# A change to a kernel

A Trainium2 kernel in Tile. Each change is traced through the code before it is run; then its result is given, and at the end why.

## The reference

~~~python
import numpy as np
def setup_inputs():
    return {
        "x": np.random.randn(8192, 8192).astype(np.float32),
    }
def reference(x: np.ndarray) -> np.ndarray:
    return np.linalg.norm(x, ord=np.inf, axis=1)
import numpy as _np_drawn
_drawn = setup_inputs
def setup_inputs():
    _np_drawn.random.seed(28297910)
    return _drawn()
~~~

## The kernel

This version passes the check below.

~~~python
from contextlib import ExitStack
import concourse.bass as bass
import concourse.tile as tile
from concourse import bass_utils, mybir
from concourse.masks import make_identity
from concourse._compat import with_exitstack
COOLDOWN = (
    [[4096, 4096]] * 7
    + [[4096, 2048, 2048]]
    + [[2048, 2048, 2048, 2048]]
    + [[2048, 2048, 1536, 1280, 1280]]
)
@with_exitstack
def kernel_body(
    ctx: ExitStack,
    tc: tile.TileContext,
    x: bass.AP,
    out: bass.AP,
):
    nc = tc.nc
    P = 128
    n_rows, n_cols = x.shape
    assert n_rows % P == 0
    T = n_rows // P
    if n_cols == 8192 and T >= len(COOLDOWN):
        chunks = [[n_cols]] * (T - len(COOLDOWN)) + COOLDOWN
    else:
        chunks = [[n_cols]] * T
    x_t = x.rearrange("(t p) m -> t p m", p=P)
    pool = ctx.enter_context(tc.tile_pool(name="sbuf", bufs=5))
    single = ctx.enter_context(tc.tile_pool(name="single", bufs=1))
    psum_pool = ctx.enter_context(tc.tile_pool(name="psum", bufs=1, space=bass.MemoryType.PSUM))
    res = single.tile([P, T], mybir.dt.float32)
    maxch = max(len(c) for c in chunks)
    if maxch > 1:
        partial = single.tile([P, maxch], mybir.dt.float32)
    for t in range(T):
        ch = chunks[t]
        assert sum(ch) == n_cols
        xt = pool.tile([P, n_cols], x.dtype)
        off = 0
        for h, w in enumerate(ch):
            dst = res[:, t : t + 1] if len(ch) == 1 else partial[:, h : h + 1]
            nc.sync.dma_start(
                out=xt[:, off : off + w],
                in_=x_t[t, :, off : off + w],
            )
            nc.vector.tensor_reduce(
                out=dst,
                in_=xt[:, off : off + w],
                axis=mybir.AxisListType.X,
                op=mybir.AluOpType.max,
                apply_absolute_value=True,
            )
            off += w
        if len(ch) > 1:
            nc.vector.tensor_reduce(
                out=res[:, t : t + 1],
                in_=partial[:, : len(ch)],
                axis=mybir.AxisListType.X,
                op=mybir.AluOpType.max,
            )
    ident = single.tile([P, P], mybir.dt.float32)
    make_identity(nc, ident)
    res_t_psum = psum_pool.tile([T, P], mybir.dt.float32)
    nc.tensor.transpose(res_t_psum, res, ident)
    res_t = single.tile([T, P], mybir.dt.float32)
    nc.vector.tensor_copy(out=res_t, in_=res_t_psum)
    nc.sync.dma_start(out=out.rearrange("(t p) -> t p", p=P), in_=res_t)
_INS = ['x']
_OUTS = [((8192,), 'float32')]
def kernel(**inputs):
    import numpy as _np
    import concourse.bacc as _bacc
    import concourse.tile as _tile
    from concourse import mybir as _mybir
    from concourse.bass_utils import run_bass_kernel_spmd as _run
    nc = _bacc.Bacc("TRN2", target_bir_lowering=False, num_devices=1)
    arrays, args = {}, []
    for name in _INS:
        a = _np.ascontiguousarray(inputs[name])
        if a.dtype.kind in "iu":
            a = a.astype(_np.int64)
        arrays[f"in_{name}_dram"] = a
        args.append(nc.dram_tensor(f"in_{name}_dram", a.shape, _mybir.dt.from_np(a.dtype), kind="ExternalInput").ap())
    for i, (shape, dtype) in enumerate(_OUTS):
        dt = _mybir.dt.from_np(_np.dtype(dtype))
        args.append(nc.dram_tensor(f"out_{i}_dram", shape, dt, kind="ExternalOutput").ap())
    with _tile.TileContext(nc) as tc:
        kernel_body(tc, *args)
    r = _run(nc, [arrays], core_ids=[0])
    got = tuple(r.results[0][f"out_{i}_dram"] for i in range(len(_OUTS)))
    return got[0]
~~~

## The check

Each version is built for the chip and then run in the instruction-level simulator with its race detector on. The run must end, and the outputs must be finite and agree with the reference within bounds. A version can fail by a data race, a semaphore race, a deadlock, NaN or inf, wrong values, a read of memory that it has not written, or a refusal by the build. The simulator fills memory that was never written with NaN and refuses most reads of bytes that still belong to an earlier tile. Tile gives a tile its slot at its first write; tiles of one tag take their slots in the order in which the code first writes them, while other ready work may be reordered; a deadlock over slots is found when the kernel is built.

## Change 1, to the kernel above

~~~diff
--- before.py
+++ after.py
@@ -1,15 +1,36 @@
 from contextlib import ExitStack
 import concourse.bass as bass
 import concourse.tile as tile
-from concourse import bass_utils, mybir
+from concourse import mybir
 from concourse.masks import make_identity
 from concourse._compat import with_exitstack
-COOLDOWN = (
-    [[4096, 4096]] * 7
-    + [[4096, 2048, 2048]]
-    + [[2048, 2048, 2048, 2048]]
-    + [[2048, 2048, 1536, 1280, 1280]]
-)
+P = 128
+R = 2
+RING = 3 * 16384
+PAD = 32
+LOAD = (1.1775e-3, 0.075)
+REDUCE = (1.0417e-3, 0.060)
+FIRST = 640
+GRAIN = 64
+def tail_pieces(n_cols, big):
+    slack = 0.0
+    lag = REDUCE[0] * FIRST + REDUCE[1]
+    rows = []
+    while True:
+        left, row = n_cols, []
+        while left:
+            w = FIRST if not rows and not row else int((lag + slack - REDUCE[1]) / REDUCE[0])
+            w = max(GRAIN, w // GRAIN * GRAIN)
+            if w >= left:
+                w = left
+            elif 2 * w > left:
+                w = (left // 2 + GRAIN - 1) // GRAIN * GRAIN
+            row.append(w)
+            left -= w
+            slack += (LOAD[0] - REDUCE[0]) * w + LOAD[1] - REDUCE[1]
+        rows.append(row[::-1])
+        if (lag + slack - REDUCE[1]) / REDUCE[0] > big:
+            return rows[::-1]
 @with_exitstack
 def kernel_body(
     ctx: ExitStack,
@@ -18,55 +39,87 @@
     out: bass.AP,
 ):
     nc = tc.nc
-    P = 128
+    f32 = mybir.dt.float32
     n_rows, n_cols = x.shape
-    assert n_rows % P == 0
-    T = n_rows // P
-    if n_cols == 8192 and T >= len(COOLDOWN):
-        chunks = [[n_cols]] * (T - len(COOLDOWN)) + COOLDOWN
-    else:
-        chunks = [[n_cols]] * T
-    x_t = x.rearrange("(t p) m -> t p m", p=P)
-    pool = ctx.enter_context(tc.tile_pool(name="sbuf", bufs=5))
+    tail = tail_pieces(n_cols, R * n_cols)
+    n_all = n_rows // P
+    if (n_all - len(tail)) % R:
+        tail.insert(0, [n_cols])
+    n_big = (n_all - len(tail)) // R
+    n_tail = len(tail)
+    split = n_big * R * P
+    x_big = x[:split].rearrange("(t p r) m -> t p (r m)", p=P, r=R)
+    x_tail = x[split:].rearrange("(t p) m -> t p m", p=P)
+    out_tail = out[split:].rearrange("(t p) -> t p", p=P)
     single = ctx.enter_context(tc.tile_pool(name="single", bufs=1))
-    psum_pool = ctx.enter_context(tc.tile_pool(name="psum", bufs=1, space=bass.MemoryType.PSUM))
-    res = single.tile([P, T], mybir.dt.float32)
-    maxch = max(len(c) for c in chunks)
-    if maxch > 1:
-        partial = single.tile([P, maxch], mybir.dt.float32)
-    for t in range(T):
-        ch = chunks[t]
-        assert sum(ch) == n_cols
-        xt = pool.tile([P, n_cols], x.dtype)
-        off = 0
-        for h, w in enumerate(ch):
-            dst = res[:, t : t + 1] if len(ch) == 1 else partial[:, h : h + 1]
-            nc.sync.dma_start(
-                out=xt[:, off : off + w],
-                in_=x_t[t, :, off : off + w],
-            )
-            nc.vector.tensor_reduce(
-                out=dst,
-                in_=xt[:, off : off + w],
-                axis=mybir.AxisListType.X,
-                op=mybir.AluOpType.max,
-                apply_absolute_value=True,
-            )
-            off += w
-        if len(ch) > 1:
-            nc.vector.tensor_reduce(
-                out=res[:, t : t + 1],
-                in_=partial[:, : len(ch)],
-                axis=mybir.AxisListType.X,
-                op=mybir.AluOpType.max,
-            )
-    ident = single.tile([P, P], mybir.dt.float32)
+    psum_pool = ctx.enter_context(
+        tc.tile_pool(name="psum", bufs=1, space=bass.MemoryType.PSUM)
+    )
+    ring = single.tile([P, RING + PAD], f32)
+    ident = single.tile([P, P], f32)
+    res_big = single.tile([P, n_big, R], f32)
+    res_tail = single.tile([P, n_tail], f32)
     make_identity(nc, ident)
-    res_t_psum = psum_pool.tile([T, P], mybir.dt.float32)
-    nc.tensor.transpose(res_t_psum, res, ident)
-    res_t = single.tile([T, P], mybir.dt.float32)
-    nc.vector.tensor_copy(out=res_t, in_=res_t_psum)
-    nc.sync.dma_start(out=out.rearrange("(t p) -> t p", p=P), in_=res_t)
+    last = single.tile([P, 32], f32)
+    last_t = single.tile([P, 32], f32)
+    nc.vector.memset(last, 0.0)
+    head = 0
+    def room(w):
+        nonlocal head
+        if head + w > RING:
+            head = 0
+        at = head
+        head += w
+        return at
+    def absmax(dst, src):
+        nc.vector.tensor_reduce(
+            out=dst,
+            in_=src,
+            axis=mybir.AxisListType.X,
+            op=mybir.AluOpType.max,
+            apply_absolute_value=True,
+        )
+    for t in range(n_big):
+        at = room(R * n_cols)
+        buf = ring[:, at : at + R * n_cols]
+        nc.sync.dma_start(out=buf, in_=x_big[t])
+        absmax(res_big[:, t, :], buf.rearrange("p (r m) -> p r m", r=R))
+    def store_early():
+        line = single.tile([n_big, P, R], f32)
+        for r in range(R):
+            ps = psum_pool.tile([n_big, P], f32, name=f"ps{r}")
+            nc.tensor.transpose(ps, res_big[:, :, r], ident)
+            nc.scalar.copy(out=line[:, :, r], in_=ps)
+        nc.sync.dma_start(
+            out=out[:split].rearrange("(t q) -> t q", q=P * R),
+            in_=line.rearrange("t p r -> t (p r)"),
+        )
+        ps = psum_pool.tile([n_tail - 1, P], f32, name="ps_tail")
+        nc.tensor.transpose(ps, res_tail[:, : n_tail - 1], ident)
+        line_tail = single.tile([n_tail - 1, P], f32)
+        nc.scalar.copy(out=line_tail, in_=ps)
+        nc.sync.dma_start(out=out_tail[: n_tail - 1], in_=line_tail)
+    for t, widths in enumerate(tail):
+        n = len(widths)
+        spots = [room(w) for w in widths[:-1]]
+        spots.append(room(widths[-1] + n - 1))
+        end = spots[-1] + widths[-1]
+        col = 0
+        for i, (w, at) in enumerate(zip(widths, spots)):
+            nc.sync.dma_start(out=ring[:, at : at + w], in_=x_tail[t, :, col : col + w])
+            col += w
+        for i, (w, at) in enumerate(zip(widths, spots)):
+            if i < n - 1:
+                absmax(ring[:, end + i : end + i + 1], ring[:, at : at + w])
+            else:
+                dst = res_tail[:, t : t + 1] if t < n_tail - 1 else last[:, 0:1]
+                absmax(dst, ring[:, at : at + w + n - 1])
+    store_early()
+    nc.vector.transpose(out=last_t, in_=last)
+    nc.sync.dma_start(
+        out=out_tail[n_tail - 1].rearrange("(b k) -> b k", k=32),
+        in_=last_t.rearrange("(b c) k -> c b k", c=32)[0],
+    )
 _INS = ['x']
 _OUTS = [((8192,), 'float32')]
 def kernel(**inputs):
~~~

### Trace

1. Hunks in order.
   - `bass_utils` leaves one import; the one in `kernel` stays. `COOLDOWN` is replaced by constants and `tail_pieces`, which picks tail widths.
   - The five-slot pool becomes one tile, `ring` [128, 49184] f32. The new splits are `x_big`, `x_tail` and `out_tail`.
   - `res` becomes `res_big` [128, n_big, 2] and `res_tail`. `last`, `last_t`, `line` and `line_tail` are added.
   - PSUM tiles are `ps0`, `ps1` and `ps_tail`. Evacuation moves to ScalarE.
   - `partial` becomes cells behind the last piece in `ring`. The last row block goes out through a vector transpose.

2. `tail_pieces(8192, 16384)` by hand. The width test is 640 + S, where each piece adds about 0.1304·w + 14.4 to S.
   - First generated row: 640, 704, 832, 960, 1088, 1216, then 1408 (halving of 2752 rounded up to 64), then 1344. The sum is 8192 and S is about 1183.
   - Second: 1792, 2048, 2176, 2176. Third: 2944, 2624, 2624. Fourth: 4032, 4160.
   - Fifth to seventh: 4096, 4096. The test value is then about 8447.
   - Further rows are single 8192 pieces adding about 1082 each. The test reads 9529, 10611, 11694, 12776, 13858, 14941, 16023, 17105, so it ends at 15 rows. The margin around 16384 is hundreds of columns.
   - A rounding difference in one width would still leave a sum of 8192, because `left -= w` runs to zero.

3. Row counts: `n_all` = 64 and 64 − 15 = 49 is odd, so `tail.insert(0, [n_cols])` gives 16 tail rows. Then n_big = 24 and split = 24·256 = 6144. The remaining 2048 rows are 16·128, so every row is covered once.

4. Space per partition: ring 196736, ident 512, res_big 192, res_tail 64, last 128, last_t 128, line 1024, line_tail 512. The total is 199296 bytes. The Trainium skill gives about 208 KiB usable (212992), leaving about 13 KB even with small padding.

5. Big loop. `room(16384)` returns 0, 16384, 32768, then 32768+16384 has set head to 49152, and the fourth call wraps to 0. Trip 12 (t=12) takes 0, and t=23 takes 32768 and leaves head = 49152.
   - The load has 65536-byte rows on both sides, shape [128, 16384], matching `t p (r m)`, since r and m are contiguous in DRAM.
   - Does the load at t=3 overwrite unread data from t=0? Both name `ring`, with overlapping slices. The DMA write follows the vector read in program order, so the tile's access history gives it a WAR wait. Being one tile needs no slot release, so no slot deadlock can arise from it.

6. The big reduce reads [128, 2, 8192] and writes `res_big[:, t, :]`, [128, 2]. The X axis is the innermost, so entry (p, t, r) is row 256t + 2p + r.

7. Tail ring positions, starting from head 49152.
   - Nine single rows take 0, 8192, 16384, 24576, 32768, 40960, 0, 8192, 16384, leaving head = 24576.
   - [4096, 4096]: 24576, then `room(4097)` = 28672, head 32769, end 32768. Next: 32769 and 36865, end 40961, head 40962.
   - Third pair: 40962, head 45058. 45058 + 4097 = 49155 > 49152, so it wraps to 0, with end 4096 and head 4097. The first piece stays at 40962 to 45058, disjoint from it.
   - [4160, 4032]: 4097 and 8257, end 12289, head 12290.
   - [2624, 2624, 2944]: 12290, 14914, 17538, end 20482, head 20484.
   - [2176, 2176, 2048, 1792]: 20484, 22660, 24836, 26884, end 28676, head 28679.
   - Last: 28679, 30023, 31431, 32647, 33735, 34695, 35527, 36231, end 36871, head 36878.
   No access passes 49152, and the pad is never touched.

8. Are the cells behind the last piece written before they are read? For the last row, i = 0..6 write 36871 to 36877. The final reduce reads `ring[:, 36231 : 36231+640+7]`, ending at 36878. The DMA fills 36231 to 36871, and the seven reduces fill the rest. Each write is a vector write followed by a vector read. The Trainium skill says such a same-engine read needs a semaphore, and the overlapping slices in one tile make it a tracked RAW. Taking absolute values of maxima again changes nothing.
   Older cells such as 32768 are later covered by the last row's load at 32647 to 33735. That load comes after their reading reduce and overlaps its slice, so it is a WAR of the kind in step 5.

9. `res_tail` columns 0..14 are written and column 15 never is. Does anything read column 15? The transpose takes `res_tail[:, : n_tail - 1]`, so no.

10. PE work in `store_early`. Inputs are `res_big[:, :, r]`, [128, 24] with step 2, and an fp32 identity; the outputs are [24, 128] fp32, 512 bytes in a bank. Three names use at most three of eight banks. If they shared a tag instead, each copy precedes the next transpose's first write, so slots would free in order. These transposes accumulate nothing.
    `nc.scalar.copy` reads PSUM and writes SBUF, which is legal for ScalarE. `line[:, :, 0]` and `line[:, :, 1]` fill all 256 columns before the store. `line` row t, column 2p + r matches `(t q)`. The tail store is [15, 128] on both sides.

11. Last block: `last` is zeroed in full, then column 0 is written by the final reduce, a tracked WAW. The vector transpose works in 32×32 blocks: `last_t[32b + c, k] = last[32b + k, c]`. Row 32b therefore holds values 32b..32b+31.
    The store takes `"(b c) k -> c b k"` at c = 0, so dim 0 steps 32 partitions with count 4 and the inner step is 1. The one-row-step rule is for compute engines. For DMA the skill's warning concerns partition steps in later dims, and here the partition step is in dim 0. Destination b·32 + k agrees. No NaN enters, thanks to the memset.

12. DRAM output ranges are 0..6143, 6144..8063 and 8064..8191: disjoint and complete. `make_identity` writes `ident` before the transposes read it.

13. Forecast: no fault was found. The riskiest new access is the final reduce over piece plus partial cells, closed by `spots.append(room(widths[-1] + n - 1))`, which keeps them contiguous and within the ring. Some residue remains on the builder's acceptance of the partition-strided store and the fp32 vector transpose. A pass is expected.

Verdict before the run: it passes the check (chance of passing: 88 in 100).

### Result

The version passed the check. It also gave the right result on a Trainium2 chip.

## Why change 1 passed

A near version produced NaN or inf:

~~~text
output 0 (8192,): relative error nan (under 2e-2 is asked for); farthest at (256,): nan for 3.556887149810791; 7936 of 8192 elements are not finite
~~~

From that version to this one (the hunks that bear on the fault; 2 others are left out):

~~~diff
--- before.py
+++ after.py
@@ -49,15 +57,68 @@
     )
     ring = single.tile([P, RING + PAD], f32)
-    pieces = []
+    ident = single.tile([P, P], f32)
+    res_big = single.tile([P, n_big, R], f32)
+    res_tail = single.tile([P, n_tail], f32)
+    make_identity(nc, ident)
+    last = single.tile([P, 32], f32)
+    last_t = single.tile([P, 32], f32)
+    nc.vector.memset(last, 0.0)
+    head = 0
+    def room(w):
+        nonlocal head
+        if head + w > RING:
+            head = 0
+        at = head
+        head += w
+        return at
+    def absmax(dst, src):
+        nc.vector.tensor_reduce(
+            out=dst,
+            in_=src,
+            axis=mybir.AxisListType.X,
+            op=mybir.AluOpType.max,
+            apply_absolute_value=True,
+        )
     for t in range(n_big):
-        pieces.append(dict(at=t % SLOTS * SLOT, w=SLOT, src=x_big[t]))
-    with tc.tile_critical(name="norm", no_gpsimd_drain=True):
-        s = nc.alloc_semaphore("ld")
-        d = nc.alloc_semaphore("dv")
-        nc.sync.dma_start(out=ring[:, :SLOT], in_=x_big[0]).then_inc(s, 16)
-        nc.vector.tensor_reduce(out=ring[:, RING:RING+2], in_=ring[:, :SLOT].rearrange("p (r m) -> p r m", r=2), axis=mybir.AxisListType.X, op=mybir.AluOpType.max, apply_absolute_value=True).wait_op(s, 16, "sem-ge").then_inc(d, 1)
-        nc.sync.dma_start(out=out[:256].rearrange("(p r) -> p r", r=2), in_=ring[:, RING:RING+2]).wait_op(d, 1, "sem-ge").then_inc(s, 16)
-        nc.gpsimd.wait_ge(s, 32)
-        nc.clear_and_free_semaphores([s, d])
+        at = room(R * n_cols)
+        buf = ring[:, at : at + R * n_cols]
+        nc.sync.dma_start(out=buf, in_=x_big[t])
+        absmax(res_big[:, t, :], buf.rearrange("p (r m) -> p r m", r=R))
+    def store_early():
+        line = single.tile([n_big, P, R], f32)
+        for r in range(R):
+            ps = psum_pool.tile([n_big, P], f32, name=f"ps{r}")
+            nc.tensor.transpose(ps, res_big[:, :, r], ident)
+            nc.scalar.copy(out=line[:, :, r], in_=ps)
+        nc.sync.dma_start(
+            out=out[:split].rearrange("(t q) -> t q", q=P * R),
+            in_=line.rearrange("t p r -> t (p r)"),
+        )
+        ps = psum_pool.tile([n_tail - 1, P], f32, name="ps_tail")
+        nc.tensor.transpose(ps, res_tail[:, : n_tail - 1], ident)
+        line_tail = single.tile([n_tail - 1, P], f32)
+        nc.scalar.copy(out=line_tail, in_=ps)
+        nc.sync.dma_start(out=out_tail[: n_tail - 1], in_=line_tail)
+    for t, widths in enumerate(tail):
+        n = len(widths)
+        spots = [room(w) for w in widths[:-1]]
+        spots.append(room(widths[-1] + n - 1))
+        end = spots[-1] + widths[-1]
+        col = 0
+        for i, (w, at) in enumerate(zip(widths, spots)):
+            nc.sync.dma_start(out=ring[:, at : at + w], in_=x_tail[t, :, col : col + w])
+            col += w
+        for i, (w, at) in enumerate(zip(widths, spots)):
+            if i < n - 1:
+                absmax(ring[:, end + i : end + i + 1], ring[:, at : at + w])
+            else:
+                dst = res_tail[:, t : t + 1] if t < n_tail - 1 else last[:, 0:1]
+                absmax(dst, ring[:, at : at + w + n - 1])
+    store_early()
+    nc.vector.transpose(out=last_t, in_=last)
+    nc.sync.dma_start(
+        out=out_tail[n_tail - 1].rearrange("(b k) -> b k", k=32),
+        in_=last_t.rearrange("(b c) k -> c b k", c=32)[0],
+    )
 _INS = ['x']
 _OUTS = [((8192,), 'float32')]
~~~

Every output row has to be stored, and a new row split could most easily break that. `split` is 24·256 = 6144. The store to `out[:split]` covers rows 0..6143, `out_tail[: n_tail - 1]` covers 6144..8063, and `out_tail[n_tail - 1]` covers 8064..8191.

The near version lacks these stores. Its only write to the output is `out=out[:256].rearrange("(p r) -> p r", r=2)`, and its `pieces` list is filled but never issued. The message counts 7936 non-finite elements, which is 8192 − 256, and reports the farthest at `(256,)`, the first row past that store. The deciding rule is in the check text: memory that was never written holds NaN.

In the ring, the riskiest read is `absmax(dst, ring[:, at : at + w + n - 1])`. `spots.append(room(widths[-1] + n - 1))` reserves its extra cells. The earlier reduces fill exactly those cells, 36871 to 36877 in the last row, so this read meets no unwritten bytes. Overlapping slices of one `ring` tile give Tile the write-after-read and read-after-write orders. The near run does not exercise this read.

The trace in hindsight. The forecast was right. Step 12, with the counts of step 3, decides it against the near version's message: the three stores are disjoint and complete. Steps 7 and 8 close the ring risk. The recount gives the same fifteen generated rows, the same ring positions up to 36878, and 199296 bytes. The doubts left open in step 13, the partition-strided store from `last_t` and the fp32 vector transpose, are settled by the passing check and by the right result on the chip. Step 10 hedged over whether the PSUM names share a tag, and either reading was safe.

To carry over. When a change splits the rows of an output into several regions, add up the row range of every store and compare the sum with the output's length. When partial results sit behind loaded data, check that the reserved count equals the cells written before the combined read.
